# A change to a kernel

A Trainium2 kernel in raw Bass. Each change is traced through the code before it is run; then its result is given, and at the end why.

## The inputs

From the reference program:

~~~python
D_MODEL = 1024
BATCH = 1
SEQ = 256
DEPTH = 2
HEAD_DIM = 64
A_HEADS = 8
A_KV_HEADS = 2
A_GROUP = A_HEADS // A_KV_HEADS
A_WINDOW = 128
A_BLOCK = 128
A_BAND_BLOCKS = 3
B_HEADS = 8
GRID_W = 64
B_MAX_ROWS = 8
B_WIN_C = 16
B_QBLOCK_C = 16
B_KBAND_C = 32
FFN_HIDDEN = -(-8 * D_MODEL // (3 * 256)) * 256
ROPE_THETA = 10000.0
EPS = 1e-6
NEG = -1e30
A_Q_W = A_HEADS * HEAD_DIM
A_KV_W = A_KV_HEADS * HEAD_DIM
B_W = B_HEADS * HEAD_DIM
IN_WIDTHS = [A_Q_W, A_KV_W, A_KV_W, B_W, B_W, B_W, D_MODEL, D_MODEL]
IN_COLS = sum(IN_WIDTHS)
IN_SPLITS = np.cumsum(IN_WIDTHS)[:-1].tolist()
N_HEADS_A = 8
HEAD_DIM_A = 64
D_A = N_HEADS_A * HEAD_DIM_A
ATTN_PATTERNS = ((128, 1), (512, 4), (2048, 16))
ATTN_BLOCK = 128
NUM_BUCKETS = 32
MAX_DISTANCE = 2048
N_HEADS_M = 4
HEAD_DIM_M = 128
D_M = N_HEADS_M * HEAD_DIM_M
CONV_K = 4
MLSTM_CHUNK = 128
P_IN = 3 * D_A + 2 * D_M
D_FF = 2816
N_EXPERTS = 8
TOP_K = 2
D_FF_E = 3584
N_DENSE = (DEPTH + 1) // 2
N_MOE = DEPTH // 2
def setup_inputs(seed=0):
    out = dict(first_inputs(seed))
    for name, value in second_inputs(seed + 1).items():
        if name != "x":
            out[name + "_2"] = value
    return out
def setup_inputs(seed=0):
    import zlib
    import numpy as np
    out = dict(_drawn_inputs(seed))
    spreads = {}
    factors = {'attn_norm_g': 7.415,
     'q_norm_a': 8.0,
     'k_norm_a': 8.0,
     'sink_a': 8.0,
     'q_norm_b': 8.0,
     'k_norm_b': 8.0,
     'rel_bias_b': 2.836,
     'rel_bias_2': 3.507,
     'b_gate_2': 8.0,
     'conv_b_2': 8.0,
     'm_norm_g_2': 25.453,
     'router_b_2': 8.0}
    for name, (base, spread) in spreads.items():
        noise = np.random.default_rng([zlib.crc32(name.encode()), seed]).standard_normal(out[name].shape)
        drawn = base * np.exp(spread * noise) if base else spread * noise
        out[name] = __import__('jax').numpy.asarray(drawn.astype(out[name].dtype))
    for name, factor in factors.items():
        out[name] = (out[name] * factor).astype(out[name].dtype)
    return out
~~~

## The kernel

This version passes the check below. Parts that the changes do not touch are left out, as marked.

~~~python
import concourse.bass as bass
from concourse import mybir
from contextlib import ExitStack
import math
import numpy as np
NEG = -1e30
EPS = 1e-6
LN_EPS = 1e-5
ALPHA = 4.0 ** 0.25
NRAW = 3
NSET = 3
SLOT = 2048
# ... lines 13 to 70 left out
    VEC[_n] = _at
    _at += _c
NVEC = _at
ROWV = 4 * 64 + 16 + 16 + 8
# ... lines 75 to 81 stand in the diff
    q = np.arange(128)[None, :]
    c[:, C_ID:C_ID + 128] = p == q
    c[:, C_ONE:C_ONE + 128] = 1.0
    c[:, C_TRI:C_TRI + 128] = p <= q
    c[:, C_MA + 128:C_MA + 256] = np.where(q <= p, 0.0, NEG)
    c[:, C_MA + 256:C_MA + 384] = np.where(q >= p, 0.0, NEG)
    k = np.arange(64)[None, :]
    cs = np.clip(55 - p % 64, 0, 48)
    c[:, C_MB:C_MB + 64] = np.where((k >= cs) & (k < cs + 16), 0.0, NEG)
# ... lines 91 to 96 stand in the diff
def distance_constants():
    one = np.zeros((32, 384), np.float32)
    ln = np.full((8, 384), NEG, np.float32)
    for j in range(256):
# ... lines 101 to 103 left out
        else:
            b = min(31, 16 + int(np.float32(np.log(np.float32(d) / np.float32(16))) / math.log(2048 / 16) * 16))
# ... lines 106 to 110 left out
class Signal:
    def __init__(self, sem, step=1):
        self.sem, self.step, self.n, self.value, self.counted = sem, step, 0, {}, False
    def mark(self, *key):
        self.n += self.step
        self.value[key] = self.n
        return self.sem, self.step
    def at(self, *key):
        return self.sem, self.value[key] if self.counted else self.value.get(key, 0)
    def now(self):
        return self.sem, self.n
class Groups:
    def __init__(self, banks, full, out):
        self.banks, self.full_sem, self.out_sem = banks, full, out
        self.number, self.at, self.uses, self.emptied = {}, 0, [0] * 8, []
    def again(self):
        self.at, self.uses = 0, [0] * 8
# ... lines 128 to 137 left out
    def bank(self, *key):
        return self.banks[self.number[key][0]]
    def fill(self, *key):
        return self.full_sem[self.number[key][0]], 1
    def full(self, *key):
        b, use = self.number[key]
        return self.full_sem[b], use + 1
    def empty(self, *key):
        self.emptied.append(self.number[key])
        return self.out_sem[self.number[key][0]], 1
    def out(self, *key):
        b, use = self.number[key]
        return self.out_sem[b], use + 1
class Dry:
# ... lines 152 to 158 stand in the diff
    def __init__(self, queue):
        self.queue, self.q, self.passed = queue, Dry(), {}
    def wait_ge(self, sem, value):
        if self.passed.get(id(sem), 0) < value:
            self.passed[id(sem)] = value
            self.q.wait_ge(sem, value)
# ... lines 165 to 170 left out
def first_slot(l, part):
    return BASE[l] + part
# ... lines 173 to 183 left out
        self.source, at = [], 0
# ... lines 185 to 196 left out
        self.place, self.before, self.turn = [], [], []
# ... lines 198 to 212 left out
            held[r] = s
def program(nc, x_d, pos_d, ws_d, vec_d, row_d, ln_d, rel_d, relb_d, rw_d, cst_d, one_d, lnc_d, out_d):
    f32, f32r = mybir.dt.float32, mybir.dt.float32r
    ALU = mybir.AluOpType
# ... lines 217 to 222 stand in the diff
        def sb(name, n, dt=f32):
            return ctx.enter_context(nc.sbuf_tensor(name, [128, n], dt))
        base = (nc.sbuf_base + 31) // 32 * 32
        ctx.enter_context(nc.sbuf_tensor("front", [128, (-base % 1024) // 4], f32))
        assert nc.sbuf_base % 1024 == 0
        raws = {f"raw{i}": sb(f"raw{i}", SLOT) for i in range(NRAW)}
        sets = [(sb(f"wh{i}", SLOT, f32r), sb(f"wl{i}", SLOT, f32r)) for i in range(NSET)]
        X = sb("X", 2048)
        h_at = (nc.sbuf_base + 31) // 32 * 32
        HH, HL = sb("HH", 2048, f32r), sb("HL", 2048, f32r)
        arena_at = (nc.sbuf_base + 31) // 32 * 32
        assert arena_at % 128 == 0
        ARENA = sb("ARENA", 22016)
        BIAS = sb("BIAS", 3072)
        CST = sb("CST", NCONST)
        VECS = sb("VECS", NVEC)
        ROW = sb("ROW", ROWV)
        RW = sb("RW", 64)
        RWS = sb("RWS", 128, f32r)
        CS = sb("CS", 512)
        TRIG = sb("TRIG", 192)
# ... lines 244 to 249 stand in the diff
        U = at("U", 0, 7168)
        GT = at("GT", 7168, 4096)
        LB = [at("L0", 11264, 2048), at("L1", 13312, 2048)]
# ... lines 253 to 261 left out
        SAME = [at(f"SAME{t}", 6400 + 64 * t, 64) for t in range(2)]
        EARLIER = at("EARLIER", 6528, 64)
        EH, EL = at("EH", 0, 3584, f32r), at("EL", 3584, 3584, f32r)
# ... lines 265 to 270 stand in the diff
            raws[f"spare{i}"] = nc.alloc_sbuf_tensor_at(f"spare{i}", [128, SLOT], f32, offset=h_at + 4 * SLOT * i)
        for i, a in enumerate((0, 2048, 4096, 14336)):
            raws[f"once{i}"] = at(f"once{i}", a, SLOT)
        banks = [ctx.enter_context(nc.psum_tensor(f"bank{i}", [128, 512], f32)) for i in range(8)]
        ident = CST[:, C_ID:C_ID + 128]
        ones = CST[:, C_ONE:C_ONE + 128]
        tri = CST[:, C_TRI:C_TRI + 128]
# ... lines 278 to 280 left out
        GW, POS = SM[:, 512:528], SM[:, 528:544]
# ... lines 282 to 290 left out
        sm = shelf(0, both + [("F", 2)])
# ... lines 292 to 301 left out
        XV = X[:, :].rearrange("p (t n) -> p t n", t=2)
# ... lines 303 to 335 left out
        def signal(name, step=1):
            signals.append(Signal(ctx.enter_context(nc.semaphore("s_" + name)), step))
            return signals[-1]
# ... lines 339 to 348 left out
        part = signal("part")
        square, mean, root, normed = signal("square"), signal("mean"), signal("root"), signal("normed")
        power = signal("power")
        scaled = signal("scaled")
        angle, trig, turns, gain = signal("angle"), signal("trig"), signal("turns"), signal("gain")
        hsquare, hsum, hmean, hroot, hnormed = (signal(n) for n in ("hsquare", "hsum", "hmean", "hroot", "hnormed"))
        cosine, sine, roped = signal("cosine"), signal("sine"), signal("roped")
        table = signal("table")
        top, raised, sinks_in, sink_exp, evened = (signal(n) for n in ("top", "raised", "sinks_in", "sink_exp", "evened"))
        merged, mixed = signal("merged"), signal("mixed")
        conved, tanhed, xc = signal("conved"), signal("tanhed"), signal("xc")
        zed, forget, forget_exp, decay, inputs, forgets = (
            signal(n) for n in ("zed", "forget", "forget_exp", "decay", "inputs", "forgets"))
        ruled = signal("ruled")
        guard_in, guard, weighed, quotient, ostat, oroot, onorm, turned = (
            signal(n) for n in ("guard_in", "guard", "weighed", "quotient", "ostat", "oroot", "onorm", "turned"))
# ... lines 365 to 370 stand in the diff
        full, out = groups.full, groups.out
        freed = {}
        until = [0]
        T, A, V, G, S = (Engine(q) for q in (nc.tensor, nc.scalar, nc.vector, nc.gpsimd, nc.sync))
# ... lines 375 to 389 left out
        def t_turn_x(b, t, unread=None):
            src = LB[0][:, 1024 * t:1024 * t + 1024] if b < 4 else XV[:, t, :]
            T.wait_ge(*ident_in.at())
            for c4 in range(2):
# ... lines 394 to 396 left out
                if b == 4:
                    T.wait_ge(*out("dn", 1, t, c4))
# ... lines 399 to 412 left out
        def t_row_groups(room, s, t, b, n, k0, step_k, lo_last):
# ... lines 414 to 418 left out
            def rounded(k):
                T.wait_ge(*hi.at(s, k // half))
                T.wait_ge(*part.at("h", b, t, (k0 + k) // 4))
# ... lines 422 to 481 left out
        def t_gate(l, j, parts=(0, 1)):
# ... lines 483 to 517 left out
        def t_down(s, src, ready, kts, name, i, tiles, after_first=None, tail=None, between=()):
            rooms = {}
            def rows(t, s_, k, k0, halves=(0, 1)):
# ... lines 521 to 569 left out
        def t_swiglu(s, lhs, ready, chunks, tiles, i, between=(), first=None):
# ... lines 571 to 579 left out
            between = list(between)
# ... lines 581 to 846 left out
        def t_router():
            def sixteen(k):
                return RWS[:, None, 16 * k:16 * k + 16].to_broadcast([128, 16, 16])
            for t in range(2):
# ... lines 851 to 855 left out
                for k in range(8):
                    T.wait_ge(*part.at("h", 7, t, k // 4))
# ... lines 858 to 862 left out
            se = sm["se"]
            room = groups.take(T, "pos")
            T.wait_ge(*part.at("xs", 0))
# ... lines 866 to 870 left out
            t_mm(room[:, 8:16], tri, se[:, 8:16], False, True).then_inc(*groups.fill("pos"))
        def t_most():
            se = sm["se"]
            room = groups.take(T, "most")
            t_mm(room[:, 0:8], ones, se[:, 0:8], True, False)
            t_mm(room[:, 0:8], ones, se[:, 8:16], False, True).then_inc(*groups.fill("most"))
        def t_gather(p):
            def move(c2, v):
                room = groups.take(T, "ga", p, v, c2)
                if p == c2 == v == 0:
                    t_unread(room, XH, 256, 6)
                for t in range(2):
                    T.wait_ge(*((tokens_in if v else part).at(*([t] if v else ["xs", t]))))
                    for i in range(2):
                        T.wait_ge(*selr.at(2 * p + i, t))
# ... lines 886 to 888 left out
                        ins = t_mm(room[:, 256 * j:256 * j + 256], (XL if v else XH)[:, a:a + 128],
                                   SELR[:, 256 * t:256 * t + 256], t == 0, t == 1)
                ins.then_inc(*groups.fill("ga", p, v, c2))
# ... lines 892 to 900 stand in the diff
                    ins = T.q.transpose(room[:, a:a + 128], SEL[:, a:a + 128], ident)
            ins.then_inc(*groups.fill("sel", p))
        def t_scatter(e, t):
            a = 256 * (e % 2) + 128 * t
            w = SELT[:, a:a + 128]
            T.wait_ge(*out("sel", e // 2))
            for h in range(2):
                room = groups.take(T, "sca", e, t, h)
                T.wait_ge(*out("dn", ("e", e), 0, h))
                t_mm(room[:, :], w, YH[:, 512 * h:512 * h + 512], True, False)
                t_mm(room[:, :], w, YL[:, 512 * h:512 * h + 512], False, True).then_inc(*groups.fill("sca", e, t, h))
        def t_last_scatter(e):
            w = [SELT[:, 256 * (e % 2) + 128 * t:256 * (e % 2) + 128 * t + 128] for t in range(2)]
            T.wait_ge(*out("sel", e // 2))
            for t in range(2):
                room = groups.take(T, "sca", e, t, 0)
                T.wait_ge(*out("dn", ("e", e), 0, 0))
                t_mm(room[:, :], w[t], YH[:, 0:512], True, False)
                t_mm(room[:, :], w[t], YL[:, 0:512], False, True).then_inc(*groups.fill("sca", e, t, 0))
            rooms = [groups.take(T, "sca", e, t, 1) for t in range(2)]
            T.wait_ge(*part.at("dn", ("e", e), 0, 1))
            for t in range(2):
                t_mm(rooms[t][:, :], w[t], YH[:, 512:1024], True, False)
            T.wait_ge(*out("dn", ("e", e), 0, 1))
            for t in range(2):
                t_mm(rooms[t][:, :], w[t], YL[:, 512:1024], False, True).then_inc(*groups.fill("sca", e, t, 1))
        def t_experts(page):
            for go in t_gather(4 * page):
                go()
            if page == 0:
# ... lines 931 to 941 stand in the diff
                        groups.skip(2)
                        sixth()
                    later[5] = past
                turn = t_swiglu(expert_slot(e), GV[e % 2], lambda k, t: out("ga", e // 2, 1, k // 2),
                                E_CHUNKS, 1, ("e", e), between)
                t_down(expert_slot(e) + 28, EV, lambda k, t: out("tu", ("e", e), k // 4, 0), 28, "dn", ("e", e), 1, turn,
                       between=later)
            t_last_scatter(8 * page + 7)
# ... lines 950 to 962 left out
        def a_hi(s):
            while a_at[0] <= min(s, until[0]):
# ... lines 965 to 972 left out
                for i in range(2):
                    A.q.activation(sets[c % NSET][0][:, half * i:half * i + half],
                                   raws[stream.place[n]][:, half * i:half * i + half],
                                   ACT.Copy).then_inc(*hi.mark(n, i))
        def a_copy(dst, key, n, scale=1.0, turned=False):
            A.wait_ge(*full(*key))
            src = groups.bank(*key)[:, 0:n]
            if turned:
                dst, src = dst.rearrange("p (a n) -> p a n", n=128), backwards(src)
            A.q.activation(dst, src, ACT.Copy, scale=scale).then_inc(*groups.empty(*key))
        def a_part(dst, src, *key):
            A.wait_ge(*full(*key))
            A.q.activation(dst, src, ACT.Copy, scale=1.0).then_inc(*part.mark(*key))
# ... lines 986 to 992 left out
        def a_square(b, t):
            if b < 4:
                for h in range(2):
                    if b == 0:
                        A.wait_ge(*x_in[t].at())
                    else:
                        A.wait_ge(*(out("wo", b // 2, t, h) if b % 2 else out("dn", b // 2 - 1, t, h)))
# ... lines 1000 to 1011 left out
        def a_gate(l, j):
            room = groups.bank("gate", l, j)
            A.wait_ge(*full("gate", l, j))
            if l < 2:
                A.q.activation(GT[:, 512 * j:512 * j + 512], room[:, :], ACT.Tanh,
                               scale=0.5).then_inc(*groups.empty("gate", l, j))
# ... lines 1018 to 1021 left out
            A.q.activation(GT[:, 512 * j + 256:512 * j + 512], room[:, 256:512], ACT.Tanh, scale=0.5,
                           bias=vec("b_gate", 16 * (l - 2) + 8 + j)).then_inc(*groups.empty("gate", l, j))
# ... lines 1024 to 1079 left out
        def a_swiglu(s, chunks, tiles, i, dst, between=(), first=None):
# ... lines 1081 to 1086 left out
            between = list(between)
# ... lines 1088 to 1200 left out
        def a_block_two(l):
# ... lines 1202 to 1215 left out
            for c in range(2):
                a_hi(s + Z2 + c + 2)
                A.wait_ge(*full("z", l, c))
                A.q.activation(ZT[:, 512 * c:512 * c + 512], groups.bank("z", l, c)[:, :], ACT.Tanh,
                               scale=0.5).then_inc(*groups.empty("z", l, c))
# ... lines 1221 to 1263 left out
            for t in range(2):
                A.wait_ge(*full("gate", l, 7))
                A.wait_ge(*out("to", l, "m", t))
                A.q.activation(OB[1][0][:, :, 128 * t:128 * t + 128],
                               O2[:, 512 * t:512 * t + 512].rearrange("p (c n) -> p c n", c=4), ACT.Copy,
                               scale=1.0).then_inc(*part.mark("om", l, t))
# ... lines 1270 to 1277 left out
        def a_router():
            def tokens(t):
                A.wait_ge(*normed.at(7, t, 1))
                A.q.activation(XH[:, 1024 * t:1024 * t + 1024], XV[:, t, :], ACT.Copy,
                               scale=1.0).then_inc(*part.mark("xs", t))
# ... lines 1283 to 1286 left out
            A.q.dma_start(BIAS[:, 0:2048], bass.AP(ln_d.tensor, 3 * 2048, [[0, 128], [1, 2048]])
# ... lines 1288 to 1292 left out
        def a_gather(p):
            def move(c2, v):
                A.wait_ge(*full("ga", p, v, c2))
                A.q.activation((GL if v else GH)[:, :].rearrange("p (i c n) -> p c i n", i=2, c=8)[:, 2 * c2:2 * c2 + 2],
                               groups.bank("ga", p, v, c2)[:, :].rearrange("p (c i n) -> p c i n", c=2, i=2), ACT.Copy,
                               scale=1.0).then_inc(*groups.empty("ga", p, v, c2))
# ... lines 1299 to 1304 stand in the diff
            if page == 0:
                a_hi(expert_slot(0) + 2)
# ... lines 1307 to 1317 stand in the diff
                    a_hi(expert_slot(e) + 28 + j + 2)
                    if j == 0:
# ... lines 1320 to 1325 stand in the diff
            e, b = 8 * page + 7, 8 + page
            total, off, ss, ve = (sm[n] for n in ("total", "off", "spread", "ve1"))
            for h in range(2):
                A.wait_ge(*out("sca", e, 1, h))
            A.q.activation(YH[:, :], XV[:, 1, :], ACT.Copy, scale=1.0,
                           accum_out=total).then_inc(*totalled.mark(b))
            A.wait_ge(*totalled.at(b))
            A.q.activation(off, total, ACT.Copy, scale=-1.0 / 1024).then_inc(*centred.mark(b))
            A.wait_ge(*centred.at(b))
            A.q.activation(YH[:, :], XV[:, 1, :], ACT.Square, bias=off[:, 0:1],
                           accum_out=ss).then_inc(*squared.mark(b))
            A.wait_ge(*squared.at(b))
            A.q.activation(ve, ss, ACT.Copy, scale=1.0 / 1024, bias=LN_EPS).then_inc(*spread.mark(b))
        def a_first_slot():
            a_at[0] = 1
            for i in range(2):
                A.wait_ge(*(first_half.at() if i == 0 else second_half.at()))
                A.q.activation(sets[0][0][:, 1024 * i:1024 * i + 1024], raws["raw0"][:, 1024 * i:1024 * i + 1024],
                               ACT.Copy).then_inc(*hi.mark(0, i))
                a_part(HV[0][:, 4 * i:4 * i + 4, 0:128],
                       groups.bank("h", 0, 0, i)[:, :].rearrange("p (c n) -> p c n", c=4), "h", 0, 0, i)
        def scalar_front():
            A.q.dma_start(GR, bass.AP(ln_d.tensor, 8192, [[0, 128], [1, 1024]])).then_inc(*g_first.mark(0))
            A.q.dma_start(CST[:, 0:128], cst_d[:, 0:128]).then_inc(*ident_in.mark())
# ... lines 1350 to 1356 left out
            A.q.activation(RWV[:, :, 0, :], RW[:, :].rearrange("p (k n) -> p k n", k=8), ACT.Copy, scale=1.0).then_inc(*part.mark("rw"))
# ... lines 1358 to 1361 left out
        def v_lo(s):
            while v_at[0] <= min(s, until[0]):
# ... lines 1364 to 1370 left out
                for i in range(2):
                    V.wait_ge(*hi.at(n, i))
                    V.q.tensor_tensor(wl[:, half * i:half * i + half], raw[:, half * i:half * i + half],
                                      wh[:, half * i:half * i + half].bitcast(f32),
                                      ALU.subtract).then_inc(*lo.mark(n, i))
        def v_lo_half(s, i):
# ... lines 1377 to 1382 left out
            V.q.tensor_tensor(wl[:, half * i:half * i + half], raws[stream.place[n]][:, half * i:half * i + half],
                              wh[:, half * i:half * i + half].bitcast(f32), ALU.subtract).then_inc(*lo.mark(n, i))
        def v_copy(dst, key, n, scale=None, turned=False):
# ... lines 1386 to 1389 left out
            if scale is None:
                V.q.tensor_copy(dst, src).then_inc(*groups.empty(*key))
            else:
                V.q.tensor_scalar(dst, src, scale, None, ALU.mult).then_inc(*groups.empty(*key))
        def v_rest(dst, src, *key):
            V.wait_ge(*part.at(*key))
            V.q.tensor_tensor(dst[1], src, dst[0].bitcast(f32), ALU.subtract).then_inc(*groups.empty(*key))
# ... lines 1397 to 1506 left out
        def v_swiglu(s, chunks, tiles, i, dst, between=(), first=None):
# ... lines 1508 to 1513 left out
            between = list(between)
# ... lines 1515 to 1538 left out
                    V.q.tensor_tensor(TU[t][:, 0:n], TT[t][:, 0:n], groups.bank("gu", i, c, t)[:, 0:n],
                                      ALU.mult).then_inc(*groups.empty("gu", i, c, t))
# ... lines 1541 to 1640 left out
        def v_even(l, a, t, n):
            su, rz = (sm[f"{x}{a}{t}"] for x in ("su", "rz"))
            for r in range(2):
                own = slice(4 * r, 4 * r + 4)
# ... lines 1645 to 1776 left out
        def v_block_two(l):
# ... lines 1778 to 1840 left out
            for h2 in range(2):
                own = slice(2 * h2, 2 * h2 + 2)
# ... lines 1843 to 1894 left out
            def open_rest(t):
                V.wait_ge(*part.at("om", l, t))
                V.q.tensor_tensor(OB[1][1][:, :, 128 * t:128 * t + 128],
                                  O2[:, 512 * t:512 * t + 512].rearrange("p (c n) -> p c n", c=4),
                                  OB[1][0][:, :, 128 * t:128 * t + 128].bitcast(f32),
                                  ALU.subtract).then_inc(*turned.mark(l, t))
            v_lo_half(s + BR, 0)
            for t in range(2):
# ... lines 1903 to 1906 left out
                V.q.tensor_tensor(o.rearrange("p (h d) -> p h d", h=4),
                                  groups.bank("pv", l, "m", t)[:, :].rearrange("p (h d) -> p h d", h=4),
                                  sm[f"rqm{t}"][:, :, None].to_broadcast([128, 4, 128]),
                                  ALU.mult).then_inc(*groups.empty("pv", l, "m", t))
# ... lines 1911 to 1914 left out
                V.wait_ge(*step.now())
# ... lines 1916 to 1918 left out
                V.wait_ge(*step.now())
                V.q.tensor_scalar(ve, ag.rearrange("p (h a) -> p h a", a=2)[:, :, 1], LN_EPS, None,
                                  ALU.add).then_inc(*ostat.mark(l, t))
# ... lines 1922 to 1936 left out
            if l == 3:
                iota = CST[:, C_IOTA:C_IOTA + 8]
                V.q.tensor_tensor(EARLIER[:, :].rearrange("p (e j) -> p e j", e=8),
                                  iota[:, None, :].to_broadcast([128, 8, 8]),
                                  iota[:, :, None].to_broadcast([128, 8, 8]), ALU.is_gt).then_inc(*step.mark())
                V.wait_ge(*step.now())
# ... lines 1943 to 1945 left out
        def v_logits(t):
# ... lines 1947 to 1949 left out
            V.q.tensor_tensor(logit, room[:, 0:8], ROW[:, 288:296], ALU.add).then_inc(*step.mark())
            V.wait_ge(*step.now())
            V.q.tensor_tensor(logit, logit, room[:, 8:16], ALU.add).then_inc(*groups.empty("rt", t))
        def v_chosen(t):
            logit, rank = sm[f"lo{t}"], sm[f"rk{t}"]
            V.wait_ge(*out("rt", t))
            other, own = logit[:, None, :].to_broadcast([128, 8, 8]), logit[:, :, None].to_broadcast([128, 8, 8])
            more = MORE[t][:, :].rearrange("p (e j) -> p e j", e=8)
            same = SAME[t][:, :].rearrange("p (e j) -> p e j", e=8)
            V.q.tensor_tensor(same, other, own, ALU.is_equal).then_inc(*step.mark())
            V.q.tensor_tensor(more[:, :, 0:8], other, own, ALU.is_gt)
            V.wait_ge(*step.now())
            V.q.tensor_tensor(more[:, :, 8:16], same, EARLIER[:, :].rearrange("p (e j) -> p e j", e=8),
                              ALU.mult).then_inc(*step.mark())
            V.wait_ge(*step.now())
            V.q.tensor_reduce(rank, more, AX.X, ALU.add).then_inc(*step.mark())
            V.wait_ge(*step.now())
            V.q.tensor_scalar(sm["se"][:, 8 * t:8 * t + 8], rank, 2.0, None, ALU.is_lt).then_inc(*chosen.mark(t))
        def v_tokens(t):
            V.wait_ge(*part.at("xs", t))
            V.q.tensor_tensor(XL[:, 1024 * t:1024 * t + 1024], XV[:, t, :],
                              XH[:, 1024 * t:1024 * t + 1024].bitcast(f32), ALU.subtract).then_inc(*tokens_in.mark(t))
        def v_router():
# ... lines 1973 to 1978 left out
            V.wait_ge(*full("pos"))
            V.q.tensor_tensor(POS, groups.bank("pos")[:, 0:16], sm["se"], ALU.mult).then_inc(*groups.empty("pos"))
            for e in range(2):
# ... lines 1982 to 1989 stand in the diff
            v_scale_x("dn", 3)
        def v_gates():
            se, most = sm["se"], sm["most"]
            for t in range(2):
                logit, d, v1, a1 = (sm[f"{n}{t}"] for n in ("lo", "d", "v1", "a1"))
                V.q.tensor_reduce(v1, logit, AX.X, ALU.max).then_inc(*step.mark())
                V.wait_ge(*step.now())
                V.q.tensor_scalar(d, logit, v1[:, 0:1], None, ALU.subtract).then_inc(*gap.mark(t))
            V.wait_ge(*full("most"))
            V.q.tensor_reduce(most, groups.bank("most")[:, 0:8], AX.X, ALU.max).then_inc(*groups.empty("most"))
            V.wait_ge(*out("most"))
            V.q.tensor_scalar(FLAG[:, :], most, 128.0, None, ALU.is_gt).then_inc(*flag.mark())
        def v_gates_end():
            for t in range(2):
                d, a1 = (sm[f"{n}{t}"] for n in ("d", "a1"))
                V.wait_ge(*gap_exp.at(t))
                V.q.tensor_tensor(d, d, sm["se"][:, 8 * t:8 * t + 8], ALU.mult).then_inc(*step.mark())
                V.wait_ge(*step.now())
                V.q.tensor_reduce(a1, d, AX.X, ALU.add).then_inc(*step.mark())
                V.wait_ge(*step.now())
                V.q.reciprocal(a1, a1).then_inc(*step.mark())
                V.wait_ge(*step.now())
                V.q.tensor_scalar(GW[:, 8 * t:8 * t + 8], d, a1[:, 0:1], None, ALU.mult).then_inc(*gate_done.mark(t))
# ... lines 2013 to 2020 stand in the diff
                else:
                    dst = SEL[:, 256 * (e % 2) + 128 * t:256 * (e % 2) + 128 * t + 128]
                V.q.tensor_scalar(dst, CST[:, C_ROW:C_ROW + 128], 128.0 * (e // 8) + 1.0,
                                  POS[:, 8 * t + e % 8:8 * t + e % 8 + 1], ALU.add, ALU.is_equal).then_inc(*mark.mark(e, t))
        def v_scatter(e, t, halves=(0, 1)):
            V.wait_ge(*gate_done.at(t))
# ... lines 2027 to 2035 stand in the diff
                    v_choose(e, selr)
                for e in (8, 9):
# ... lines 2038 to 2055 stand in the diff
            e, b = 8 * page + 7, 8 + page
            for h in range(2):
                for t in range(2):
                    v_scatter(e, t, (h,))
            st, ag, ve = (sm[n] for n in ("st0", "ag0", "ve0"))
            for h in range(2):
                V.wait_ge(*out("sca", e, 0, h))
                ins = V.q.bn_stats(st[:, 6 * h:6 * h + 6], XV[:, 0, 512 * h:512 * h + 512])
            ins.then_inc(*step.mark())
            V.wait_ge(*step.now())
            V.q.bn_aggr(ag, st).then_inc(*step.mark())
            V.wait_ge(*step.now())
            V.q.tensor_scalar(ve, ag[:, 1:2], LN_EPS, None, ALU.add).then_inc(*mean.mark(b, 0))
# ... lines 2069 to 2078 left out
            V.wait_ge(*step.now())
            for t in range(2):
                o, rs = NORMED[t], sm[f"rv{t}"]
                V.wait_ge(*root.at(b, t))
                for h in range(2):
                    c = slice(512 * h, 512 * h + 512)
                    V.q.scalar_tensor_tensor(o[:, c], o[:, c], rs[:, 0:1], BIAS[:, 1024 + 512 * h:1536 + 512 * h],
                                             ALU.mult, ALU.add).then_inc(*normed.mark(b, t, h))
        def vector_front():
# ... lines 2088 to 2091 left out
            for i in range(2):
                V.wait_ge(*hi.at(0, i))
                V.q.tensor_tensor(sets[0][1][:, 1024 * i:1024 * i + 1024], raws["raw0"][:, 1024 * i:1024 * i + 1024],
                                  sets[0][0][:, 1024 * i:1024 * i + 1024].bitcast(f32),
                                  ALU.subtract).then_inc(*lo.mark(0, i))
# ... lines 2097 to 2102 left out
            V.wait_ge(*part.at("rw"))
            V.q.tensor_tensor(RWV[:, :, 1, :], RW[:, :].rearrange("p (k n) -> p k n", k=8),
                              RWV[:, :, 0, :].bitcast(f32), ALU.subtract).then_inc(*router_split.mark())
# ... lines 2106 to 2111 left out
        def g_power(o, x):
            G.wait_ge(*power.at())
            return G.q.tensor_tensor(o, x, PW[:, 0:x.shape[1]], ALU.pow)
        def g_lo(b):
# ... lines 2116 to 2118 left out
            for i, c in enumerate((slice(0, half), slice(half, 3 * half // 2))):
                G.wait_ge(*hi.at(n, i))
                G.q.tensor_tensor(wl[:, c], raws[stream.place[n]][:, c], wh[:, c].bitcast(f32),
                                  ALU.subtract).then_inc(*pool_lo.mark(n, i))
        def g_norm(b):
            for t in range(2):
                G.wait_ge(*(spread.at(b) if b >= 8 and t == 1 else mean.at(b, t)))
# ... lines 2126 to 2129 left out
        def g_turns(l):
            for j in range(2):
                G.wait_ge(*trig.at(j))
            G.wait_ge(*small_in.at())
            for t in range(2):
                for w in range(2):
                    g = ROW[:, 128 * l + 64 * w:128 * l + 64 * w + 64]
                    base = 256 * t + 128 * w
                    for hf in range(2):
# ... lines 2139 to 2144 left out
                        if hf == 0:
                            ins.then_inc(*turns.mark(l, t, w, "sine"))
                            G.wait_ge(*turns.at(l, t, w, "sine"))
                            ins = G.q.tensor_scalar(CS[:, a:a + 32], CS[:, a:a + 32], -1.0, None, ALU.mult)
                        ins.then_inc(*turns.mark(l, t, w, hf))
        def g_head_norm(l, a, t):
            G.wait_ge(*hmean.at(l, a, t))
            g_power(sm[f"hrs{a}{t}"], sm[f"hms{a}{t}"]).then_inc(*hroot.mark(l, a, t))
        def g_sines(l, t):
            if t == 1:
                G.wait_ge(*out("h", 2 * l, 1, 1))
            G.wait_ge(*hnormed.at(l, "a", t))
            G.wait_ge(*turns.at(l, t, 1, 1))
# ... lines 2158 to 2166 left out
        def pool_front():
            g_norm(0)
            G.wait_ge(*small_in.at())
            for i in (0, 2):
                G.q.tensor_scalar(BV[i], BV[i], 0.125, None, ALU.mult).then_inc(*gain.mark("qk", i))
# ... lines 2172 to 2183 left out
            G.q.tensor_scalar(b_gate, b_gate, 0.5, None, ALU.mult).then_inc(*gain.mark("gate"))
            for l in (2, 3):
                for t in range(2):
                    G.wait_ge(*ostat.at(l, t))
                    g_power(sm[f"rvm{t}"], sm[f"vem{t}"]).then_inc(*oroot.mark(l, t))
# ... lines 2189 to 2194 stand in the diff
                if stream.split[stream.before[n]]:
                    S.wait_ge(*lo_of(stream.before[n]).at(stream.before[n], 1))
                    if stream.before[n] in SECOND.values():
                        S.wait_ge(*last_quarter.at(stream.before[n]))
                else:
                    S.wait_ge(*full("if", 2 if stream.before[n] < BASE[3] else 3))
            if r.startswith("more"):
                if n < BASE[1] + HID:
                    S.wait_ge(*full("to", 0 if n < BASE[1] + 2 else 1, "b", 1))
                elif n < BASE[2] + 2:
# ... lines 2205 to 2207 left out
            elif r.startswith("once"):
# ... lines 2209 to 2214 left out
        def sync_front():
            def x_tile(t):
                S.q.dma_start(XV[:, t, :], x_d[0, 128 * t:128 * t + 128, :]).then_inc(*x_in[t].mark())
            x_tile(0)
            for i, mark in enumerate((first_half, second_half)):
                S.q.dma_start(raws["raw0"][:, 1024 * i:1024 * i + 1024],
                              bass.AP(ws_d.tensor, 1024 * i, [[2048, 128], [1, 1024]])).then_inc(*mark.mark())
# ... lines 2222 to 2224 left out
            S.q.dma_start(CST[:, 128:NCONST], cst_d[:, 128:NCONST]).then_inc(*cst_in.mark())
            S.q.dma_start(VECS[:, :], vec_d).then_inc(*small_in.mark())
            S.q.dma_start(ROW[:, :], bass.AP(row_d.tensor, 0, [[0, 128], [1, ROWV]])).then_inc(*small_in.mark())
# ... lines 2228 to 2232 left out
            for n in range(3, expert_slot(8)):
                s_slot(n)
                if n == BASE[1] + HID + 4:
                    S.wait_ge(*scr_out.at())
                    S.wait_ge(*out("sc", 1, "b", 1, 3))
                    S.q.dma_start(BIAS[:, 0:2048].rearrange("p (h k) -> p h k", h=8),
                                  bass.AP(scr.tensor, 0, [[1, 128], [384, 8], [1, 256]])).then_inc(*bias_in.mark(2))
# ... lines 2240 to 2242 left out
        def store(b, arrived):
# ... lines 2244 to 2248 left out
            S.wait_ge(*arrived.now())
# ... lines 2250 to 2289 left out
        before = [dict(e.passed) for e in engines]
# ... lines 2291 to 2300 left out
    I = {k: _np.asarray(v) for k, v in inputs.items()}
# ... lines 2302 to 2339 left out
~~~

## The check

Each version is built for the chip and then run in the instruction-level simulator with its race detector on. The run must end, and the outputs must be finite and agree with the reference within bounds. A version can fail by a data race, a semaphore race, a deadlock, NaN or inf, wrong values, a read of memory that it has not written, or a refusal by the build. The simulator fills memory that was never written with NaN and refuses most reads of bytes that still belong to an earlier tile. The race detector takes semaphore waits and drains, with what follows from them, as order. Queue order serves between TensorE's matmuls and transposes, except in the row-tile case below; on another engine it does not order a compute instruction's write after an earlier compute instruction's read, whatever the distance. It also counts as data races, when nothing orders them, two engines on one PSUM bank and 32-partition quadrant, reads included; two matmuls from different row tiles of one tiling mode into one bank and quadrant; and two Pool instructions in which different Q7 cores both read or both write the same 16 partitions, the cores being counted from each operand's start partition. A wait on an engine's compute instruction covers its earlier compute instructions. Most reads of SBUF or PSUM bytes last written under another tensor's name are refused, padding included.

## Change 1, to the kernel above

~~~diff
--- before.py
+++ after.py
@@ -75,7 +75,8 @@
 C_ID, C_ONE, C_TRI, C_MA, C_ROW, C_MB, C_INV, C_IOTA = 0, 128, 256, 384, 896, 1024, 1088, 1120
 C_CAUS = C_MA
 C_OWN = 1128
-NCONST = 1136
+C_ROWS, C_KEPT = 1136, 1144
+NCONST = 1152
 def constants():
     c = np.zeros((128, NCONST), np.float32)
     p = np.arange(128)[:, None]
@@ -91,6 +92,8 @@
     c[:, C_INV:C_INV + 32] = (10000.0 ** (-np.arange(32) / 32)).astype(np.float32)[None, :]
     c[:, C_IOTA:C_IOTA + 8] = 8.0 - np.arange(8)[None, :]
     c[:, C_ROW:C_ROW + 128] = q
+    c[:, C_ROWS:C_ROWS + 8] = 128.0 * np.arange(8)[None, :]
+    c[:, C_KEPT:C_KEPT + 7] = 1.0
     for h in range(4):
         c[40 * h:40 * h + 8, C_OWN:C_OWN + 8] = np.eye(8)
     return c
@@ -152,7 +155,7 @@
     def op(self, *args, **kwargs):
         return self
     matmul = transpose = activation = tensor_copy = tensor_tensor = tensor_scalar = scalar_tensor_tensor = op
-    tensor_reduce = tensor_tensor_reduce = bn_stats = bn_aggr = reciprocal = memset = dma_start = then_inc = op
+    tensor_reduce = tensor_tensor_reduce = bn_stats = bn_aggr = reciprocal = memset = dma_start = indirect_dma_start = then_inc = op
     def wait_ge(self, sem, value):
         return self
 class Engine:
@@ -217,6 +220,7 @@
     ACT = mybir.ActivationFunctionType
     AX = mybir.AxisListType
     scr = nc.dram_tensor("scratch_rel", (8, 384), f32).ap()
+    parts = nc.dram_tensor("scratch_parts", (7 * 128, 1024), f32).ap()
     stream = Stream()
     ctx = ExitStack()
     with ctx:
@@ -244,6 +248,8 @@
         SM = sb("SM", 544)
         FLAG = sb("FLAG", 1, mybir.dt.int32)
         POSI = sb("POSI", 2, mybir.dt.int32)
+        ROWS = sb("ROWS", 4, mybir.dt.int32)
+        PICK = sb("PICK", 84)
         def at(name, offset, n, dt=f32):
             assert offset + n <= 22016
             return nc.alloc_sbuf_tensor_at(name, [128, n], dt, offset=arena_at + 4 * offset)
@@ -265,6 +271,8 @@
         XH, XL = at("XH", 7168, 2048, f32r), at("XL", 9216, 2048, f32r)
         YH, YL = at("YH", 14336, 1024, f32r), at("YL", 15360, 1024, f32r)
         GH, GL = at("GH", 16384, 2048, f32r), at("GL", 18432, 2048, f32r)
+        Y = [at(f"Y{i}", 14336 + 1024 * i, 1024) for i in range(2)]
+        CHOICE = [at(f"CHOICE{i}", 16384 + 1024 * i, 1024) for i in range(4)]
         SEL, SELR, SELT = at("SEL", 20480, 512), at("SELR", 20992, 512, f32r), at("SELT", 21504, 512, f32r)
         for i in range(2):
             raws[f"more{i}"] = at(f"more{i}", 16384 + 2048 * i, SLOT)
@@ -365,6 +373,9 @@
         step, last_step = signal("step"), signal("last_step")
         router_split, gap, gap_exp, gate_done, chosen, tokens_in = (
             signal(n) for n in ("router_split", "gap", "gap_exp", "gate_done", "chosen", "tokens_in"))
+        picked, choice_weight, added = signal("picked"), signal("choice_weight"), signal("added")
+        part_out = [signal(f"part{i}_out", 16) for i in range(2)]
+        choice_in = [signal(f"choice{i}_in", 16) for i in range(4)]
         flag, select, selr, yhi, ydone = (signal(n) for n in ("flag", "select", "selr", "yhi", "ydone"))
         groups = Groups(banks, *([ctx.enter_context(nc.semaphore(f"s_{n}{i}")) for i in range(8)]
                                  for n in ("full", "out")))
@@ -892,9 +903,9 @@
             if p % 4 == 0:
                 return [lambda c2=c2, v=v: move(c2, v) for v in range(2) for c2 in range(4)]
             return [lambda c2=c2, v=v: move(c2, v) for c2 in range(4) for v in range(2)]
-        def t_turn_sel(p):
+        def t_turn_sel(p, own=(0, 1)):
             room = groups.take(T, "sel", p)
-            for i in range(2):
+            for i in own:
                 for t in range(2):
                     T.wait_ge(*select.at(2 * p + i, t))
                     a = 256 * i + 128 * t
@@ -931,11 +942,13 @@
                 t_most()
             for e in range(8 * page, 8 * page + 8):
                 between, later = [], []
-                if e % 8:
+                if page and e % 8:
                     between += [lambda t=t: t_scatter(e - 1, t) for t in range(2)]
-                if e % 2 == 0:
+                if page and e % 2 == 0:
                     between += [lambda: t_turn_sel(e // 2)]
-                elif e % 8 < 7:
+                elif e == 6:
+                    between += [lambda: t_turn_sel(3, (1,))]
+                elif e % 2 and e % 8 < 7:
                     later = t_gather(e // 2 + 1)
                     sixth = later[5]
                     def past():
@@ -1299,6 +1312,15 @@
             if p % 4 == 0:
                 return [lambda c2=c2, v=v: move(c2, v) for v in range(2) for c2 in range(4)]
             return [lambda c2=c2, v=v: move(c2, v) for c2 in range(4) for v in range(2)]
+        def a_last_select():
+            A.wait_ge(*full("sel", 3))
+            A.q.activation(SELT[:, 256:512], groups.bank("sel", 3)[:, 256:512],
+                           ACT.Copy).then_inc(*groups.empty("sel", 3))
+        def a_down_copy(e):
+            if e >= 2:
+                A.wait_ge(*part_out[e % 2].at(e - 2))
+            for h in range(2):
+                a_copy(Y[e % 2][:, 512 * h:512 * h + 512], ("dn", ("e", e), 0, h), 512)
         def a_experts(page):
             for go in a_gather(4 * page):
                 go()
@@ -1307,11 +1329,13 @@
                 a_gates()
             for e in range(8 * page, 8 * page + 8):
                 between, later = [], []
-                if e % 8:
+                if page and e % 8:
                     between += [lambda: None] * 2
-                if e % 2 == 0:
+                if page and e % 2 == 0:
                     between += [lambda: a_copy(SELT[:, :], ("sel", e // 2), 512)]
-                elif e % 8 < 7:
+                elif e == 6:
+                    between += [a_last_select]
+                elif e % 2 and e % 8 < 7:
                     later = a_gather(e // 2 + 1)
                 turn = a_swiglu(expert_slot(e), E_CHUNKS, 1, ("e", e), EV, between)
                 for j in range(14):
@@ -1320,6 +1344,12 @@
                         turn()
                     if 3 <= j < 3 + len(later):
                         later[j - 3]()
+                if e < 7:
+                    a_down_copy(e)
+                    continue
+                if e == 7:
+                    for x in (5, 6):
+                        A.wait_ge(*part_out[x % 2].at(x))
                 for h in range(2):
                     a_part(YH[:, 512 * h:512 * h + 512], groups.bank("dn", ("e", e), 0, h)[:, :], "dn", ("e", e), 0, h)
         def a_last_spread(page):
@@ -1982,8 +2012,6 @@
                 v_choose(e, selr)
             v_tokens(0)
             v_tokens(1)
-            for e in range(2):
-                v_choose(e, select)
             v_lo(expert_slot(0) + 1)
             v_gates()
             V.wait_ge(*tokens_in.at(1))
@@ -2013,8 +2041,10 @@
         def v_choose(e, mark):
             p = e // 2
             V.wait_ge(*out("pos"))
-            if p:
-                V.wait_ge(*(out("ga", p - 1, 1, 3) if mark is selr else out("sel", p - 1)))
+            if p and mark is selr:
+                V.wait_ge(*out("ga", p - 1, 1, 3))
+            elif p >= 4:
+                V.wait_ge(*out("sel", p - 1))
             for t in range(2):
                 if mark is selr:
                     dst = SELR[:, 256 * t + 128 * (e % 2):256 * t + 128 * (e % 2) + 128]
@@ -2027,9 +2057,49 @@
             for h in halves:
                 o = XV[:, t, 512 * h:512 * h + 512]
                 V.wait_ge(*full("sca", e, t, h))
-                V.wait_ge(*(out("sca", e - 1, t, h) if e else scaled.at("dn", 3)))
+                V.wait_ge(*(out("sca", e - 1, t, h) if e > 7 else added.at(t, 1)))
                 V.q.scalar_tensor_tensor(o, groups.bank("sca", e, t, h)[:, :], GW[:, 8 * t + e % 8:8 * t + e % 8 + 1],
                                          o, ALU.mult, ALU.add).then_inc(*groups.empty("sca", e, t, h))
+        def v_rows():
+            kept, rows, pos, se = (v.rearrange("p (t n) -> p t n", t=2)
+                                   for v in (PICK[:, 0:16], PICK[:, 16:32], POS, sm["se"]))
+            V.wait_ge(*out("pos"))
+            V.q.scalar_tensor_tensor(kept, pos, 128.0, CST[:, None, C_KEPT:C_KEPT + 8].to_broadcast([128, 2, 8]),
+                                     ALU.is_le, ALU.mult).then_inc(*step.mark())
+            V.q.tensor_tensor(rows, pos, CST[:, None, C_ROWS:C_ROWS + 8].to_broadcast([128, 2, 8]), ALU.add)
+            V.wait_ge(*step.now())
+            V.q.tensor_tensor(kept, kept, se, ALU.mult).then_inc(*step.mark())
+            V.wait_ge(*step.now())
+            V.q.tensor_tensor(rows, rows, kept, ALU.mult).then_inc(*step.mark())
+            V.wait_ge(*step.now())
+            V.q.tensor_reduce(PICK[:, 64:66], rows, AX.X, ALU.max)
+            V.q.tensor_reduce(PICK[:, 66:68], rows, AX.X, ALU.add).then_inc(*step.mark())
+            V.wait_ge(*step.now())
+            V.q.tensor_tensor(PICK[:, 66:68], PICK[:, 66:68], PICK[:, 64:66], ALU.subtract).then_inc(*step.mark())
+            V.wait_ge(*step.now())
+            V.q.tensor_scalar(ROWS[:, :], PICK[:, 64:68], -1.0, 0.0, ALU.add, ALU.max).then_inc(*picked.mark())
+        def v_choice_weights():
+            kept, rows, gates, own = (PICK[:, 16 * i:16 * i + 16].rearrange("p (t n) -> p t n", t=2) for i in range(4))
+            for t in range(2):
+                V.wait_ge(*gate_done.at(t))
+            V.wait_ge(*picked.at())
+            V.q.tensor_tensor(own, rows, PICK[:, 64:66][:, :, None].to_broadcast([128, 2, 8]), ALU.is_equal)
+            V.q.tensor_tensor(PICK[:, 32:48], GW, PICK[:, 0:16], ALU.mult).then_inc(*step.mark())
+            V.wait_ge(*step.now())
+            V.q.tensor_reduce(PICK[:, 70:72], gates, AX.X, ALU.add)
+            V.q.tensor_tensor(own, own, gates, ALU.mult).then_inc(*step.mark())
+            V.wait_ge(*step.now())
+            V.q.tensor_reduce(PICK[:, 68:70], own, AX.X, ALU.add).then_inc(*step.mark())
+            V.wait_ge(*step.now())
+            V.q.tensor_tensor(PICK[:, 70:72], PICK[:, 70:72], PICK[:, 68:70],
+                              ALU.subtract).then_inc(*choice_weight.mark())
+        def v_add_choice(i):
+            c, t = i // 2, i % 2
+            V.wait_ge(*choice_in[i].at())
+            V.wait_ge(*(added.at(t, 0) if c else scaled.at("dn", 3)))
+            V.wait_ge(*choice_weight.at())
+            V.q.scalar_tensor_tensor(XV[:, t, :], CHOICE[i][:, :], PICK[:, 68 + i:69 + i], XV[:, t, :], ALU.mult,
+                                     ALU.add).then_inc(*added.mark(t, c))
         def v_experts(page):
             if page:
                 for e in (8, 9):
@@ -2038,18 +2108,21 @@
                     v_choose(e, select)
             for e in range(8 * page, 8 * page + 8):
                 between = []
-                if e % 8:
+                if page and e % 8:
                     between += [lambda t=t, e=e: v_scatter(e - 1, t) for t in range(2)]
                 if e == 0:
-                    between += [lambda: None, v_gates_end]
+                    between += [lambda: None, v_gates_end, v_rows, v_choice_weights]
                 if e % 2 and e % 8 < 7:
-                    between += [lambda x=x, m=m: v_choose(x, m) for m in (selr, select) for x in (e + 1, e + 2)]
+                    between += [lambda x=x, m=m: v_choose(x, m) for m in (selr, select) for x in (e + 1, e + 2)
+                                if page or m is selr or x == 7]
                 turn = v_swiglu(expert_slot(e), E_CHUNKS, 1, ("e", e), EV, between)
                 for j in range(14):
                     v_lo(expert_slot(e) + 28 + j + 2)
                     if j == 0:
                         turn()
-                for h in range(2):
+                    if e == 7 and 6 <= j < 10:
+                        v_add_choice(j - 6)
+                for h in range(2) if e > 6 else ():
                     v_rest([d[:, 512 * h:512 * h + 512] for d in (YH, YL)], groups.bank("dn", ("e", e), 0, h)[:, :],
                            "dn", ("e", e), 0, h)
         def v_last_norm(page):
@@ -2189,6 +2262,21 @@
                 g_norm(2 * l + 1)
                 if l == 2:
                     g_norm(6)
+            g_parts()
+        def g_parts():
+            for e in range(7):
+                for h in range(2):
+                    G.wait_ge(*out("dn", ("e", e), 0, h))
+                G.q.dma_start(parts[128 * e:128 * e + 128, :], Y[e % 2][:, :]).then_inc(*part_out[e % 2].mark(e))
+            G.wait_ge(*picked.at())
+            for x in (5, 6):
+                G.wait_ge(*part_out[x % 2].at(x))
+            G.wait_ge(*full("gu", ("e", 7), 6, 0))
+            for i in range(4):
+                G.q.indirect_dma_start(
+                    out=CHOICE[i][:, :], out_offset=None, in_=parts,
+                    in_offset=bass.IndirectOffsetOnAxis(ap=ROWS[:, i:i + 1], axis=0),
+                    bounds_check=7 * 128 - 1, oob_is_err=False).then_inc(*choice_in[i].mark())
         def s_slot(n):
             r = stream.place[n]
             if stream.before[n] is not None:
~~~

### Trace

1. The hunks, in order.
 - Constants: C_ROWS at 1136 and C_KEPT at 1144; NCONST goes from 1136 to 1152. Row bases are 0, 128, .., 896; kept is seven ones and a zero.
 - Dry gains `indirect_dma_start`.
 - A DRAM tensor `parts` [896, 1024].
 - SBUF ROWS (4 int32) and PICK (84 fp32).
 - Arena names Y0 at 14336, Y1 at 15360, CHOICE0..3 at 16384..20480, over YH, YL, GH and GL.
 - Nine semaphores.
 - T: on page 0 no scatter for e<7; one transpose group ("sel", 3) for expert 7.
 - A: `a_last_select`, `a_down_copy`; at e=7 waits before YH.
 - V: `v_choose` waits, scatter's base wait, `v_rows`, `v_choice_weights`, `v_add_choice`; `v_rest` only for e>6.
 - G: `g_parts`, with seven stores and four indirect loads.

2. Space. Growth is 64 bytes (CST), 32 (ROWS padded) and 352 (PICK padded), 448 in all. The visible total: raws 24576, sets 49152, X 8192, HH/HL 16384, ARENA 88064, BIAS 12288, CST 4608, ROW 1184, RW 256, RWS 512, CS 2048, TRIG 768, SM 2176, FLAG/POSI/ROWS 96, PICK 352, together 210656. The Trainium skill's SBUF page gives about 208 KiB usable. That leaves about 2,200 for VECS and the front padding. NVEC is formed in left-out lines, so the sum stays open, with no overflow shown.

3. Row arithmetic. `v_choose` compares q + 1 with POS on page 0, so a chosen token sits in row POS-1, and an unchosen one has POS 0. `kept` = (pos <= 128) * C_KEPT * se, which drops expert 7 and overflow. `rows` = (pos + 128e) * kept. With two kept experts, the maximum and sum minus maximum are the two rows. For experts 2 and 5 at positions 10 and 3 these are 643 and 266; after -1, 642 and 265, which are 128*5+2 and 128*2+9. With none kept the values are 0, clamped to row 0. The largest is 6*128+127 = 895, the bound itself.
 Weights: `own` marks the row equal to the maximum. If the maximum is 0, every `gates` entry is 0, so all-ones `own` does no harm. The second weight is the sum minus the first. With one kept expert it is exactly 0, and row 0 of `parts` is finite. Columns 64:68 and 68:72 both follow c*2+t, as does `c, t = i // 2, i % 2`.

4. Same-engine order on V. The skill's VectorE page warns that a read after write on one engine needs a semaphore. In `v_rows`, the unmarked write of `rows` comes after the marked `kept`. Does the next wait miss it? It does, but the next instruction touches only `kept` and `se`. That one marks `step`, and waiting for it covers the earlier `rows` write before `rows * kept`. The max reduce is unmarked, the add reduce behind it marked; the wait covers both. In `v_choice_weights`, unmarked `own` precedes the marked gates product, and the wait covers both. The reduce into 70:72 precedes the marked `own * gates`, again covered. `picked` is waited for before 64:66 and `rows` are used again. All closed.

5. Operands. ROWS is int32 written from exact fp32 integers. The broadcasts are on SBUF inputs, of forms already used for RWS and iota. The indirect load is issued from GpSimd, where the skill's DMA page puts it. The index is [128, 1], output [128, 1024], source rows 1024 wide. No dtype changes, and each destination is named once.

6. Y ring. Expert 0: A waits for full dn, copies two halves into Y0, raising out; G waits for both and stores, part0 = 16. Expert 1: Y1, part1 = 16. Expert 2: `A.wait_ge(*part_out[e % 2].at(e - 2))` needs part0 >= 16 before Y0. Expert 6 needs at(4) = 32+16 = 48 on part0. Thus one store per semaphore is in flight. At e=7, A waits for at(5)=48 and at(6)=64 before YH. V's YL write waits for `part.at("dn", ("e", 7), ..)`, raised later by A, so it too follows store 5. The bytes T reads at e=7 were last written as YH and YL. Older raw data named once3 shares 14336; its split readers precede the matmuls, which precede full dn of expert 0.

7. Gather from `parts`. G waits for at(5) and at(6); those counts include every earlier store on each semaphore. All 896 rows are written by then. ROWS is ordered by `picked`.

8. CHOICE over GH/GL. Readers are expert 7's gate/up matmuls. Down has 28 k-tiles with key k//4, so chunks run 0..6. `full("gu", ("e", 7), 6, 0)` is the last chunk's group. Could a matmul of another group read GH later? Line 1538 has V multiply TT by this bank as the chunk's final product; the fill order inside `t_swiglu` is left out, so this alone stays unproved. A's gather writes precede T's reads. The last gather of page 0 is p=3, under e=5.

9. Selection. At e=5 V runs selr 6, selr 7, select 7. T at e=6 transposes `own=(1,)`, waiting for select(7, t), into bank columns 256..511. A copies exactly those into SELT 256:512, and the last scatter uses 256*(7%2) = 256. SEL columns 0:256 are never read on page 0. On page 1, p=4 waits for out("sel", 3), which exists. No unwritten byte is read.

10. Dropped V waits. For e<7 V no longer waits for dn. Can V overwrite EL while T still reads it in down? A waits for full dn of e in `a_down_copy` before its next `a_swiglu`, which makes EH. V's remainder needs that EH, so it follows, if the left-out v_swiglu lines subtract EH as `v_rest` does. Slot lows keep their own waits in `v_lo`.

11. X updates. The c=0 add waits for `scaled.at("dn", 3)`, c=1 for added(t, 0), and expert 7's scatter for added(t, 1). Page 1 goes on with out("sca", e-1), e=8 using sca 7. Page 1's GH writes follow selr(8), issued by V after the adds; A gets there through T, and a wait on a V instruction covers its earlier ones.

12. Deadlock. V stops at e=7, j=6 for choice 0. G needs stores 5 and 6, dn 6 and gu chunk 6. V has already made lows through expert_slot+28+8 and run `turn` at j=0, so T can finish chunk 6. A has copied dn 6 earlier and waits for stores only. The wait chain has no return to V's later lows. Bank numbers shift because scatter groups vanish; `groups.take` is left out, but the dn banks of experts 0 to 6 are emptied by A without any wait on later T work. G's new code stands after `g_norm(6)` and `g_norm(7)`, so no earlier norm is held.

13. Weighing. The riskiest access is the CHOICE load over GH/GL, closed by the wait on the last gu chunk; next is Y reuse, closed by part_out. Space, the semaphore total and bank order rest on unseen lines without visible evidence against them. No fault was found; the forecast is a pass.

Verdict before the run: it passes the check (chance of passing: 75 in 100).

### Result

The version passed the check. It also gave the right result on a Trainium2 chip.

## Why change 1 passed

A near version failed with a data race:

~~~text
RaceCondition: Single-core race (core 0)
READ(PICK) without proper synchronization with prior op WRITE(PICK) which is DVE instruction #1430, but this READ is only synchronized with DVE instructions through #1429.
Prior Instruction I-19831 : DVE TensorTensor out=[dt.float32@PICK_set+48:[[84, 128], [1, 16]]] in=[dt.float32@PICK_set+16:[[84, 128], [1, 16]], dt.float32@PICK_set+64:[[84, 128], [1, 2], [0, 8]]] op=AluOpType.is_equal 
Current Instruction I-19834 : DVE TensorTensor out=[dt.float32@PICK_set+48:[[84, 128], [1, 16]]] in=[dt.float32@PICK_set+48:[[84, 128], [1, 16]], dt.float32@PICK_set+32:[[84, 128], [1, 16]]] op=AluOpType.mult  update:S[s_step]++1
~~~

From that version to this one:

~~~diff
--- before.py
+++ after.py
@@ -2084,6 +2084,6 @@
                 V.wait_ge(*gate_done.at(t))
             V.wait_ge(*picked.at())
+            V.q.tensor_tensor(own, rows, PICK[:, 64:66][:, :, None].to_broadcast([128, 2, 8]), ALU.is_equal)
             V.q.tensor_tensor(PICK[:, 32:48], GW, PICK[:, 0:16], ALU.mult).then_inc(*step.mark())
-            V.q.tensor_tensor(own, rows, PICK[:, 64:66][:, :, None].to_broadcast([128, 2, 8]), ALU.is_equal)
             V.wait_ge(*step.now())
             V.q.tensor_reduce(PICK[:, 70:72], gates, AX.X, ALU.add)
~~~

The easiest place to break is `own` in `v_choice_weights`: its `is_equal` write carries no `then_inc`, yet `own * gates` reads it after only `V.wait_ge(*step.now())`. What saves it is its position. It is issued before `V.q.tensor_tensor(PICK[:, 32:48], GW, PICK[:, 0:16], ALU.mult).then_inc(*step.mark())`, and a wait on an engine's compute instruction covers its earlier compute instructions, a rule stated in the check.

The near version issued `own` after that marked product. The same wait then reached only the product. The message says so: I-19831, the `is_equal` into PICK+48, is DVE instruction #1430, while the reader I-19834 is synchronized only through #1429, likely the marked product. The diff moves just this one line.

The VectorE page says its DRAIN does not make a same-engine read after write safe. In the near version, however, the reduce into `PICK[:, 70:72]` stands between writer and reader, and that page measured one intervening DVE op removing the stale read. Whether the near order harms a chip is therefore unclear; no chip run of it is shown.

The other reuses have printed waits: `part_out` guards the Y buffers and the gather from `parts`, and the `gu` wait precedes the loads into CHOICE.

The trace in hindsight. The forecast was right. Step 4 decided it: "unmarked `own` precedes the marked gates product, and the wait covers both" is exactly what the near version's message confirms. No step's reasoning is false here, though the product that step 8 places at line 1538 stands at line 1539, since 1538 is the last of the left-out lines. The result settles for this version these open doubts: the space sum in step 2 (210656 bytes before VECS and front padding, with NVEC left out), the order of chunk 6 against later reads of GH and GL in step 8, the EL overwrite in step 10 and the shifted bank numbers in step 12. Those steps rested on left-out lines and said so for 2, 8, 10 and 12; in step 6 the claim that older `once3` readers precede the matmuls also rested on unseen lines.

To carry over. When a change adds Vector chains in which only some writes carry a semaphore mark, check that each unmarked write is issued before the marked instruction whose value its reader waits for.
